# A change to a kernel

A Trainium2 kernel in Tile for eight cores. Each change is traced through the code before it is run; then its result is given, and at the end why.

## The inputs

From the reference program:

~~~python
D_MODEL = 2048
BATCH = 1
SEQ = 256
DEPTH = 1
CHUNK = 64
HEAD_DIM = 64
A_Q_HEADS = D_MODEL // 2 // HEAD_DIM
A_KV_HEADS = A_Q_HEADS // 8
A_GROUP = A_Q_HEADS // A_KV_HEADS
A_WINDOW = 128
A_WINDOW_CHUNKS = A_WINDOW // CHUNK
B_HEADS = D_MODEL // 2 // HEAD_DIM
B_LEFT_CHUNKS = 8
B_REL_CLIP = 256
T5_BUCKETS = 32
T5_MAX_DIST = 128
D_FF = -(-8 * D_MODEL // (3 * 256)) * 256
A_QW = A_Q_HEADS * HEAD_DIM
A_KVW = A_KV_HEADS * HEAD_DIM
B_W = B_HEADS * HEAD_DIM
IN_COLS = A_QW + 2 * A_KVW + 3 * B_W + 2 * D_MODEL
EPS = 1e-6
NEG = -1e30
kernel_name = 'hybrid_swa_sink_chunk_relbias_block'
_drawn_inputs = setup_float32
def setup_float32(seed: int = 0) -> dict:
    key = jax.random.key(0)
    ks = jax.random.split(key, 17)
    def nrm(k, shape, scale):
        return jax.random.normal(k, shape, jnp.float32) * scale
    return {
        'x': nrm(ks[0], (BATCH, SEQ, D_MODEL), 1.0),
        'norm_mix_g': 1.0 + nrm(ks[1], (DEPTH, D_MODEL), 0.02),
        'w_in': nrm(ks[2], (DEPTH, D_MODEL, IN_COLS), D_MODEL ** -0.5),
        'q_norm_a': 1.0 + nrm(ks[3], (DEPTH, HEAD_DIM), 0.02),
        'k_norm_a': 1.0 + nrm(ks[4], (DEPTH, HEAD_DIM), 0.02),
        'sink_a': nrm(ks[5], (DEPTH, A_Q_HEADS), 1.0),
        't5_bias': nrm(ks[6], (T5_BUCKETS, A_Q_HEADS), 0.3),
        'q_norm_b': 1.0 + nrm(ks[7], (DEPTH, HEAD_DIM), 0.02),
        'k_norm_b': 1.0 + nrm(ks[8], (DEPTH, HEAD_DIM), 0.02),
        'rel_bias_b': nrm(ks[9], (DEPTH, B_HEADS, 2 * B_REL_CLIP + 1), 0.3),
        'w_branch_a': nrm(ks[10], (DEPTH, A_QW, D_MODEL), A_QW ** -0.5),
        'w_branch_b': nrm(ks[11], (DEPTH, B_W, D_MODEL), B_W ** -0.5),
        'w_out': nrm(ks[12], (DEPTH, D_MODEL, D_MODEL), D_MODEL ** -0.5),
        'norm_ffn_g': 1.0 + nrm(ks[13], (DEPTH, D_MODEL), 0.02),
        'w_ffn_gate': nrm(ks[14], (DEPTH, D_MODEL, D_FF), D_MODEL ** -0.5),
        'w_ffn_up': nrm(ks[15], (DEPTH, D_MODEL, D_FF), D_MODEL ** -0.5),
        'w_ffn_down': nrm(ks[16], (DEPTH, D_FF, D_MODEL), D_FF ** -0.5),
    }
def setup_float32(seed=0):
    import zlib
    import numpy as np
    out = dict(_drawn_inputs(seed))
    spreads = {}
    factors = {'norm_mix_g': 8.0,
     'q_norm_a': 8.0,
     'k_norm_a': 8.0,
     'sink_a': 8.0,
     'q_norm_b': 8.0,
     'k_norm_b': 8.0,
     'norm_ffn_g': 3.788}
    for name, (base, spread) in spreads.items():
        noise = np.random.default_rng([zlib.crc32(name.encode()), seed]).standard_normal(out[name].shape)
        drawn = base * np.exp(spread * noise) if base else spread * noise
        out[name] = __import__('jax').numpy.asarray(drawn.astype(out[name].dtype))
    for name, factor in factors.items():
        out[name] = (out[name] * factor).astype(out[name].dtype)
    return out
def setup_inputs():
    return {k: jnp.asarray(v).astype(jnp.bfloat16) for k, v in setup_float32(0).items()}
~~~

## The kernel

This version passes the check below.

~~~python
import ml_dtypes
import numpy as np
import concourse.bass as bass
from concourse import mybir
AX = ("core_a", "core_b", "hbm")
BF = mybir.dt.bfloat16
F16 = mybir.dt.float16
F32 = mybir.dt.float32
I32 = mybir.dt.int32
ALU = mybir.AluOpType
ACT = mybir.ActivationFunctionType
XY = mybir.AxisListType
ET = mybir.EngineType
EPS = 1e-6
NEG = -1e30
def input_shard_spec():
    return {
        "w_branch_a": (None, None, AX),
        "w_branch_b": (None, None, AX),
        "w_out": (None, None, AX),
        "w_ffn_gate": (None, None, AX),
        "w_ffn_up": (None, None, AX),
        "w_ffn_down": (None, None, AX),
        "norm_ffn_g": (None, AX),
    }
def _bucket_onehot():
    rel = np.arange(-256, 128)
    nb, max_exact = 16, 8
    ret = (rel > 0).astype(np.int32) * nb
    n = np.abs(rel)
    large = max_exact + (
        np.log(np.maximum(n, 1) / max_exact) / np.log(128 / max_exact) * (nb - max_exact)
    ).astype(np.int32)
    large = np.minimum(large, nb - 1)
    b = ret + np.where(n < max_exact, n, large)
    return (b[None, :] == np.arange(32)[:, None]).astype(ml_dtypes.bfloat16)
def _masks():
    m = np.zeros((2, 128, 256), np.float32)
    m[0, :64, 192:] = NEG
    m[1, :64, 192:] = NEG
    m[1, :64, :64] = NEG
    m[1, 64:, :128] = NEG
    return m[:, ::-1].astype(ml_dtypes.bfloat16)
def kernel(tc, ins, outs):
    nc = tc.nc
    PE, DVE, AC, PL, SP = nc.tensor, nc.vector, nc.scalar, nc.gpsimd, nc.sync
    G = [list(range(8))]
    out = outs[0]
    eye = np.eye(128, dtype=np.float32)
    c_ident = nc.inline_tensor(
        np.concatenate([eye, eye[::-1]], 1).astype(ml_dtypes.bfloat16), name="c_ident"
    )
    c_onehot = nc.inline_tensor(_bucket_onehot(), name="c_onehot")
    c_masks = nc.inline_tensor(_masks(), name="c_masks")
    fl = np.zeros((8, 2), np.float32)
    fl[:4, 0] = 1.0
    fl[4:, 1] = 1.0
    c_flags = nc.inline_tensor(fl, name="c_flags")
    e_dram = nc.dram_tensor("e_dram", [4, 384], BF)
    def ids(e):
        pid = e.partition_id()
        a = pid // 4
        g = pid % 4
        return pid, a, g
    def within(v, lo, hi):
        return nc.s_assert_within(
            v, lo, hi,
            skip_runtime_bounds_check_because="one of the two terms is always zero: pid // 4 is 0 or 1",
        )
    sp_pid, sp_a, sp_g = ids(SP)
    offq = 1280 + sp_g * 256 - sp_a * 1280
    offk = (1 - sp_a) * (1280 + sp_g * 256) + 1024
    offv = (1 - sp_a) * (2304 + sp_g * 256) + 1024
    dv_pid, dv_a, dv_g = ids(DVE)
    win = ins["w_in"][0].rearrange("(k p) n -> p k n", p=128)
    x = ins["x"][0].rearrange("(t p) d -> p t d", p=128)
    sb = tc.sbuf_pool(name="sb", bufs=1)
    tmp = tc.sbuf_pool(name="tmp", bufs=2)
    ps = tc.psum_pool(name="ps", bufs=1)
    with sb as sb, tmp as tmp, ps as ps, tc.manual_schedule(engines={ET.PE, ET.SP, ET.DVE, ET.Activation}):
        def bank(tag="acc", dt=F32, shape=None, bufs=None):
            return ps.tile(
                shape or [128, 512], dt, tag=tag, name=tag,
                bufs=bufs or {"acc": 4, "tp": 2, "pd": 2}[tag],
            )
        oT_all = sb.tile([128, 8, 2, 256], BF, name="oT_all")
        mT_all = sb.tile([128, 8, 2, 256], BF, name="mT_all")
        hT_all = sb.tile([128, 8, 2, 256], BF, name="hT_all")
        ss_all = sb.tile([128, 8, 2], F32, name="ss_all")
        act_all = sb.tile([128, 5, 8, 256], BF, name="act_all")
        acth_all = sb.tile([128, 9, 256], BF, name="acth_all")
        out_all = sb.tile([128, 2, 8, 256], BF, name="out_all")
        shared = [oT_all, mT_all, hT_all, ss_all, act_all, acth_all, out_all]
        zt = sb.tile([128, 256], BF, name="zt")
        DVE.memset(zt[:], 0.0)
        wz = bank()
        for i in range(18):
            PE.matmul(wz[:, 0:256], zt[:, 0:128], zt[:], start=True, stop=True)
        onesb = sb.tile([128, 1], BF, name="onesb")
        DVE.memset(onesb[:], 1.0)
        onesf = sb.tile([128, 128], F32, name="onesf")
        DVE.memset(onesf[:], 1.0)
        warm = sb.tile([128, 1], F32, name="warm")
        DVE.memset(warm[:], 0.0)
        ident2 = sb.tile([128, 256], BF, name="ident2")
        AC.dma_start(out=ident2[:], in_=c_ident[:, :])
        ident = ident2[:, 0:128]
        flip = ident2[:, 128:256]
        par = sb.tile([16, 128], BF, name="par")
        AC.dma_start(out=par[:], in_=ins["norm_mix_g"][0].rearrange("(k p) -> k p", p=128))
        oneh = sb.tile([32, 384], BF, name="oneh")
        AC.dma_start(out=oneh[:], in_=c_onehot[:, :])
        AC.activation(warm[:], warm[:], ACT.Exp)
        xs = sb.tile([128, 2, 2048], BF, name="xs", tag="xs")
        for j in range(4):
            SP.dma_start(
                out=xs[:, :, j * 512 : (j + 1) * 512], in_=x[:, :, j * 512 : (j + 1) * 512]
            )
        wqkv = sb.tile([128, 3, 16, 256], BF, name="wqkv", tag="wqkv")
        def load_sec(s, off, k, n=4):
            return SP.dma_start(
                out=wqkv[:, s, k : k + n, :], in_=win[:, k : k + n, bass.ds(off, 256)]
            )
        load_sec(0, offk, 0)
        load_sec(0, offk, 4)
        flags = sb.tile([128, 2], F32, name="flags")
        SP.dma_start(
            out=flags[:], in_=c_flags[bass.ds(sp_pid, 1), :].partition_broadcast(128)
        )
        t5s = sb.tile([32, 4], BF, name="t5s")
        SP.dma_start(out=t5s[:], in_=ins["t5_bias"][:, bass.ds(sp_g * 4, 4)])
        load_sec(0, offk, 8)
        rbs = sb.tile([4, 384], BF, name="rbs")
        SP.dma_start(out=rbs[:], in_=ins["rel_bias_b"][0, bass.ds(sp_g * 4, 4), 0:384])
        load_sec(0, offk, 12)
        load_sec(1, offq, 0)
        load_sec(1, offq, 4)
        par2 = sb.tile([6, 128], BF, name="par2")
        for i, n in enumerate(("q_norm_a", "k_norm_a", "q_norm_b", "k_norm_b")):
            src = ins[n][0:1, :]
            dup = bass.AP(src.tensor, src.offset, [[64, 1], [0, 2], [1, 64]])
            PL.dma_start(
                out=par2[2 + i : 3 + i, :].rearrange("o (r d) -> o r d", r=2), in_=dup
            )
        PL.dma_start(out=par2[0:2, :], in_=ins["norm_ffn_g"][0].rearrange("(k p) -> k p", p=128))
        hds, kos, vos = [], [], []
        for j in range(4):
            hds.append(DVE.snap(within((1 - dv_a) * j + dv_a * (dv_g // 2), 0, 3)))
            kos.append(DVE.snap(within((1 - dv_a) * (64 * j) + dv_a * (dv_g // 2) * 64, 0, 192)))
            vos.append(
                DVE.snap(within((1 - dv_a) * (64 * j) + dv_a * (128 + (dv_g // 2) * 64), 0, 192))
            )
        touch = sb.tile([128, 8], BF, name="touch")
        DVE.tensor_copy(touch[:], zt[:, bass.ds(kos[0], 8)])
        tp = bank("tp", BF, [128, 1024])
        PE.transpose(tp[:, 0:16], par[:, :], ident[0:16, 0:16])
        prm = sb.tile([128, 16], F32, name="prm")
        DVE.tensor_copy(prm[:], tp[:, 0:16])
        xT = sb.tile([128, 16, 256], F16, name="xT")
        ssx = sb.tile([128, 2, 4], F32, name="ssx")
        prmb = prm[:].rearrange("p (k o) -> p k o", o=1)
        for q in range(8):
            tp = bank(("tp", "pd", "acc", "tp")[q % 4], BF, [128, 1024])
            for i in range(2):
                k = 2 * q + i
                for t in range(2):
                    PE.transpose(
                        tp[:, i * 256 + t * 128 : i * 256 + t * 128 + 128],
                        xs[:, t, k * 128 : (k + 1) * 128], ident,
                    )
            if q % 2 == 0:
                DVE.tensor_tensor(
                    xT[:, 2 * q : 2 * q + 2, :],
                    tp[:, 0:512].rearrange("p (k r) -> p k r", k=2),
                    prmb[:, 2 * q : 2 * q + 2, :].to_broadcast([128, 2, 256]), ALU.mult,
                )
            else:
                for i in range(2):
                    k = 2 * q + i
                    AC.activation(
                        xT[:, k, :], tp[:, i * 256 : (i + 1) * 256], ACT.Copy, scale=prm[:, k : k + 1]
                    )
        def squares():
            for j in range(4):
                for t in range(2):
                    junk = tmp.tile([128, 512], BF, name="junk", tag="junk%d" % t)
                    xj = xs[:, t, j * 512 : (j + 1) * 512]
                    if t == 0:
                        AC.activation(junk[:], xj, ACT.Square, accum_out=ssx[:, t, j : j + 1])
                    else:
                        DVE.scalar_tensor_tensor(
                            junk[:], xj, 1.0, xj, ALU.mult, ALU.mult, accum_out=ssx[:, t, j : j + 1]
                        )
        def rsqrt(dst, z, n):
            y = dst
            DVE.tensor_scalar(
                y.bitcast(I32), z.bitcast(I32), -0.5, float(0x5F3759DF), ALU.mult, ALU.add
            )
            for _ in range(2):
                a = tmp.tile([128, n], F32, name="nwt", tag="nwt%d" % n)
                DVE.tensor_mul(a[:], y, y)
                DVE.scalar_tensor_tensor(a[:], a[:], -0.5, z, ALU.mult, ALU.mult)
                DVE.scalar_tensor_tensor(y, a[:], 1.5, y, ALU.add, ALU.mult)
        def sect(s):
            p = bank()
            def part(k0, k1):
                for k in range(k0, k1):
                    for t in range(2):
                        PE.matmul(
                            p[:, t * 256 : (t + 1) * 256], xT[:, k, t * 128 : (t + 1) * 128],
                            wqkv[:, s, k, :], start=(k == 0 and t == 0), stop=(k == 15),
                            skip_group_check=True,
                        )
            return p, part
        def rnorm(p, nm):
            sq = tmp.tile([128, 512], BF, name="sq")
            AC.activation(sq[:], p[:], ACT.Square)
            ssq = sb.tile([128, 2, 4], F32, name="ssq" + nm)
            DVE.reduce_sum(ssq[:], sq[:].rearrange("p (t h d) -> p t h d", t=2, h=4), XY.X)
            z = sb.tile([128, 2, 4], F32, name="z" + nm)
            DVE.scalar_tensor_tensor(
                z[:], ssq[:], 1.0 / 64,
                epsx[:].rearrange("p (t o) -> p t o", o=1).to_broadcast([128, 2, 4]),
                ALU.mult, ALU.add,
            )
            r = sb.tile([128, 2, 4], F32, name="r" + nm)
            rsqrt(r[:].rearrange("p t h -> p (t h)"), z[:].rearrange("p t h -> p (t h)"), 8)
            return r
        def transposed(src, nm, gain):
            tp = bank("tp", F16, [128, 1024])
            for c in range(2):
                for t in range(2):
                    PE.transpose(
                        tp[:, c * 256 + t * 128 : c * 256 + (t + 1) * 128],
                        src[:, t, c * 128 : (c + 1) * 128], identh[:],
                    )
            o = sb.tile([128, 2, 256], F16, name=nm)
            v = tp[:, 0:512].rearrange("p (c r) -> p c r", c=2)
            if gain is None:
                DVE.tensor_copy(o[:], v)
            else:
                DVE.tensor_scalar(o[:], v, gain, None, ALU.mult)
            return o
        pk, kpart = sect(0)
        kpart(0, 8)
        t5f = sb.tile([32, 4], BF, name="t5f")
        DVE.tensor_scalar(t5f[:], t5s[:], flags[0:32, 1:2], None, ALU.mult)
        selb = sb.tile([4, 4], BF, name="selb")
        DVE.tensor_scalar(selb[:], ident[0:4, 0:4], flags[0:4, 0:1], None, ALU.mult)
        ep = bank()
        PE.matmul(ep[0:4, 0:384], t5f[:], oneh[:], start=True, stop=False)
        PE.matmul(ep[0:4, 0:384], selb[:], rbs[:], start=False, stop=True)
        es = sb.tile([4, 384], BF, name="es")
        DVE.tensor_copy(es[:], ep[0:4, 0:384])
        squares()
        SP.dma_start(out=e_dram[:, :], in_=es[:])
        load_sec(1, offq, 8)
        load_sec(1, offq, 12)
        maskt = sb.tile([128, 256], BF, name="maskt")
        SP.dma_start(
            out=maskt[:],
            in_=c_masks[bass.ds(sp_a, 1), :, :].rearrange("o p c -> (o p) c"),
        )
        sinkb = sb.tile([128, 4], BF, name="sinkb")
        SP.dma_start(
            out=sinkb[:], in_=ins["sink_a"][0:1, bass.ds(sp_g * 4, 4)].partition_broadcast(128)
        )
        load_sec(2, offv, 0)
        ub = sb.tile([128, 4, 257], BF, name="ub")
        SP.dma_start(
            out=ub[:, :, 0:256], in_=bass.AP(e_dram, 1, [[1, 128], [384, 4], [1, 256]])
        )
        for k in range(4, 16, 4):
            load_sec(2, offv, k)
        wg = sb.tile([128, 2, 16, 256], BF, name="wg", tag="wg")
        for s in range(2):
            off = 4352 + 2048 * s + sp_pid * 256
            for k in range(0, 16, 8):
                SP.dma_start(out=wg[:, s, k : k + 8, :], in_=win[:, k : k + 8, bass.ds(off, 256)])
        xres = sb.tile([128, 2, 256], BF, name="xres")
        SP.dma_start(out=xres[:], in_=x[:, :, bass.ds(sp_pid * 256, 256)])
        wbr = sb.tile([128, 16, 256], BF, name="wbr")
        for i, n in enumerate(("w_branch_b", "w_branch_a")):
            SP.dma_start(
                out=wbr[:, i * 8 : i * 8 + 8, :],
                in_=ins[n][0].rearrange("(k p) n -> p k n", p=128),
            )
        tp = bank("tp", BF, [128, 1024])
        PE.transpose(tp[:, 0:6], par2[:, :], ident[0:6, 0:6])
        prm2 = sb.tile([128, 6], F32, name="prm2")
        DVE.tensor_copy(prm2[:], tp[:, 0:6])
        kpart(8, 16)
        identh = sb.tile([128, 128], F16, name="identh")
        DVE.tensor_copy(identh[:], ident)
        msx = sb.tile([128, 2], F32, name="msx")
        DVE.reduce_sum(msx[:], ssx[:], XY.X)
        zx = sb.tile([128, 2], F32, name="zx")
        DVE.tensor_scalar(zx[:], msx[:], 1.0 / 2048, EPS, ALU.mult, ALU.add)
        epsx = sb.tile([128, 2], F32, name="epsx")
        DVE.tensor_scalar(epsx[:], zx[:], EPS, None, ALU.mult)
        gq = sb.tile([128, 4], F32, name="gq")
        DVE.scalar_tensor_tensor(gq[:, 0:1], prm2[:, 2:3], 0.125, prm2[:, 3:4], ALU.mult, ALU.mult)
        DVE.scalar_tensor_tensor(gq[:, 1:2], prm2[:, 4:5], 0.125, prm2[:, 5:6], ALU.mult, ALU.mult)
        DVE.tensor_mul(gq[:, 2:3], gq[:, 0:1], flags[:, 1:2])
        DVE.scalar_tensor_tensor(
            gq[:, 3:4], gq[:, 1:2], flags[:, 0:1], gq[:, 2:3], ALU.mult, ALU.add
        )
        gf = sb.tile([128, 2], F32, name="gf")
        DVE.tensor_scalar(gf[:], prm2[:, 0:2], 0.5, None, ALU.mult)
        twoI = sb.tile([128, 128], BF, name="twoI")
        DVE.tensor_scalar(twoI[:], ident, 2.0, None, ALU.mult)
        pq, qpart = sect(1)
        rk = rnorm(pk, "k")
        ksel = sb.tile([128, 2, 4, 64], F16, name="ksel")
        pkv = pk[:].rearrange("p (t n) -> p t n", t=2)
        for j in range(4):
            DVE.tensor_tensor(
                ksel[:, :, j, :], pkv[:, :, bass.ds(kos[j], 64)],
                rk[:, :, bass.ds(hds[j], 1)].to_broadcast([128, 2, 64]), ALU.mult,
            )
        qpart(0, 16)
        rx = sb.tile([128, 2], F32, name="rx")
        rsqrt(rx[:], zx[:], 2)
        dg = sb.tile([128, 2, 128], F32, name="dg")
        for t in range(2):
            DVE.tensor_scalar(dg[:, t, :], ident, rx[:, t : t + 1], None, ALU.mult)
        for j in range(4):
            PL.tensor_tensor(ub[:, j, 0:256], ub[:, j, 0:256], maskt[:], ALU.add)
        negb = sb.tile([128, 1], F32, name="negb")
        DVE.tensor_scalar(negb[:], flags[:, 0:1], NEG, None, ALU.mult)
        DVE.tensor_scalar(
            ub[:, :, 256:257].rearrange("p j o -> p (j o)"), sinkb[:], flags[:, 1:2], negb[:, 0:1],
            ALU.mult, ALU.add,
        )
        pv, vpart = sect(2)
        vpart(0, 2)
        kT = transposed(ksel[:].rearrange("p t h d -> p t (h d)"), "kT", None)
        rq = rnorm(pq, "q")
        qn = sb.tile([128, 8, 64], F16, name="qn")
        DVE.tensor_tensor(
            qn[:], pq[:].rearrange("p (a d) -> p a d", d=64),
            rq[:].rearrange("p t (h o) -> p (t h) o", o=1).to_broadcast([128, 8, 64]), ALU.mult,
        )
        vpart(2, 11)
        psS = []
        for j in range(4):
            p = bank("acc" if j < 2 else "pd")
            PE.matmul(p[:, 0:129], flip, ub[:, j, 128:257], start=True, stop=False, skip_group_check=True)
            PE.matmul(p[:, 129:386], flip, ub[:, j, :], start=False, stop=False, skip_group_check=True)
            psS.append(p)
            if j == 1:
                vpart(11, 13)
        qT = transposed(qn[:].rearrange("p (t h) d -> p t (h d)", t=2), "qT", gq[:, 3:4])
        vpart(13, 16)
        for j in range(4):
            p = psS[j]
            b0, c = (j % 2) * 64, j // 2
            q_, k_ = qT[b0 : b0 + 64, c, :], kT[b0 : b0 + 64, c, :]
            PE.matmul(p[:, 0:128], q_[:, 0:128], k_[:, 0:128], start=False, stop=True, skip_group_check=True)
            PE.matmul(p[:, 129:385], q_[:, 128:256], k_, start=False, stop=True, skip_group_check=True)
        P, ls = [], []
        vn = sb.tile([128, 2, 256], BF, name="vn")
        for t in range(2):
            AC.activation(
                vn[:, t, :], pv[:, t * 256 : (t + 1) * 256], ACT.Copy, scale=rx[:, t : t + 1]
            )
        def soft1(j):
            p = psS[j]
            nm = tmp.tile([128, 2], F32, name="nm", bufs=4)
            DVE.reduce_max(nm[:, 1:2], p[:, 129:386], XY.X)
            DVE.reduce_max(nm[:, 0:1], p[:, 0:129], XY.X)
            DVE.tensor_scalar(nm[:], nm[:], -1.0, None, ALU.mult)
            pt = sb.tile([128, 386], BF, name="P%d" % j)
            l = tmp.tile([128, 2], F32, name="l", bufs=4)
            AC.activation(pt[:, 0:129], p[:, 0:129], ACT.Exp, bias=nm[:, 0:1], accum_out=l[:, 0:1])
            AC.activation(pt[:, 129:386], p[:, 129:386], ACT.Exp, bias=nm[:, 1:2], accum_out=l[:, 1:2])
            P.append(pt)
            ls.append(l)
        def soft2(j):
            pt, l = P[j], ls[j]
            ri = tmp.tile([128, 2], F32, name="ri", bufs=4)
            DVE.reciprocal(ri[:], l[:])
            DVE.tensor_scalar(pt[:, 0:128], pt[:, 0:128], ri[:, 0:1], None, ALU.mult)
            DVE.tensor_scalar(pt[:, 129:385], pt[:, 129:385], ri[:, 1:2], None, ALU.mult)
        vsel = sb.tile([128, 2, 4, 64], BF, name="vsel")
        th = sb.tile([128, 2, 2, 256], F32, name="th", tag="th")
        Rx = sb.tile([128, 256], F32, name="Rx")
        def gate(s, m):
            p = bank()
            def part(k0, k1):
                for k in range(k0, k1):
                    PE.matmul(
                        p[:, 0:256], wg[:, s, k, m * 128 : (m + 1) * 128], xT[:, k, :],
                        start=(k == 0), stop=(k == 15),
                    )
            def fin():
                DVE.tensor_tensor(th[:, s, m, :], p[:, 0:256], Rx[:], ALU.mult)
                AC.activation(th[:, s, m, :], th[:, s, m, :], ACT.Tanh, scale=0.5)
            return part, fin
        PT = []
        def ptrans(j):
            tp = bank("tp", BF, [128, 1024])
            for i, o in enumerate((0, 129, 257)):
                PE.transpose(tp[:, i * 128 : (i + 1) * 128], P[j][:, o : o + 128], ident)
            o = sb.tile([128, 384], BF, name="PT%d" % j)
            DVE.tensor_copy(o[:], tp[:, 0:384])
            PT.append(o)
        oT = sb.tile([128, 2, 256], BF, name="oT")
        def attnv(c):
            po = bank()
            for jj in range(2):
                j = 2 * c + jj
                o_ = po[jj * 64 : jj * 64 + 64, :]
                PE.matmul(o_[:, 0:128], vsel[:, 0, j, :], PT[j][:, 0:128], start=True, stop=True)
                PE.matmul(o_[:, 128:256], vsel[:, 0, j, :], PT[j][:, 128:256], start=True, stop=False)
                PE.matmul(o_[:, 128:256], vsel[:, 1, j, :], PT[j][:, 256:384], start=False, stop=True)
            return DVE.tensor_copy(oT[:, c, :], po[:, 0:256])
        cc_cm = tc.collective(
            replica_groups=G, shared_outs=[t[:] for t in shared], sems=20
        )
        with cc_cm as cc:
            nsem = [0]
            def bcast(dst, src, pat):
                s = cc.sems[nsem[0]]
                nsem[0] += 1
                n = cc.remote_dma_broadcast_einops(dst, src, remote_sem=s, repeat=pat)
                cc.wait_inc(s, n, acquire=[dst])
            g00, f00 = gate(0, 0)
            soft1(0)
            soft1(1)
            g00(0, 8)
            pr = bank()
            for t in range(2):
                PE.matmul(pr[:, t * 128 : (t + 1) * 128], onesf[:], dg[:, t, :], start=True, stop=True)
            DVE.tensor_copy(Rx[:], pr[:, 0:256])
            g00(8, 16)
            soft2(0)
            soft1(2)
            for j in range(4):
                DVE.tensor_copy(vsel[:, :, j, :], vn[:, :, bass.ds(vos[j], 64)])
            ptrans(0)
            soft2(1)
            soft1(3)
            g10, f10 = gate(1, 0)
            g10(0, 6)
            ptrans(1)
            soft2(2)
            g10(6, 10)
            attnv(0)
            bcast(oT_all[:, :, 0, :], oT[:, 0, :], "R p r -> S p R r")
            f00()
            g10(10, 16)
            ptrans(2)
            soft2(3)
            g01, f01 = gate(0, 1)
            g01(0, 6)
            ptrans(3)
            g01(6, 9)
            o_done = attnv(1)
            bcast(oT_all[:, :, 1, :], oT[:, 1, :], "R p r -> S p R r")
            f10()
            g01(9, 16)
            f01()
            g11, f11 = gate(1, 1)
            g11(0, 16)
            f11()
            def after(dma, inst):
                tc.add_manual_dep(
                    dma.ins, inst.ins.name,
                    mybir.DependencyInfo(mybir.DependencyClass.Sync, mybir.DependencyReason.DATA),
                    reason="exchange goes into the DMA queues before the later weights",
                )
            wo = sb.tile([128, 16, 256], BF, name="wo", tag="xs")
            wor = ins["w_out"][0].rearrange("(k p) n -> p k n", p=128)
            gr = ins["w_ffn_gate"][0].rearrange("(k p) n -> p k n", p=128)
            ur = ins["w_ffn_up"][0].rearrange("(k p) n -> p k n", p=128)
            for k in range(0, 16, 8):
                SP.dma_start(out=wo[:, k : k + 8, :], in_=wor[:, k : k + 8, :])
            wgt0 = sb.tile([128, 16, 256], BF, name="wgt0")
            wmid = sb.tile([128, 16, 768], BF, name="wmid")
            wup1 = sb.tile([128, 16, 384], BF, name="wup1", tag="wg")
            def load_wgt0(k):
                return SP.dma_start(out=wgt0[:, k : k + 4, :], in_=gr[:, k : k + 4, 0:256])
            after(load_wgt0(0), o_done)
            mT = sb.tile([128, 2, 256], BF, name="mT")
            for m in range(2):
                pb, pa = bank(), bank()
                def br(p, lo, c, first, last):
                    for i in range(4):
                        PE.matmul(
                            p[:, 0:256], wbr[:, (lo + i) * 2 + c, m * 128 : (m + 1) * 128],
                            oT_all[:, lo + i, c, :], start=(first and i == 0), stop=(last and i == 3),
                        )
                br(pb, 0, 0, True, False)
                br(pa, 4, 0, True, False)
                br(pa, 4, 1, False, True)
                br(pb, 0, 1, False, True)
                tb = tmp.tile([128, 256], F32, name="tb")
                ta = tmp.tile([128, 256], F32, name="ta")
                DVE.scalar_tensor_tensor(ta[:], th[:, 0, m, :], 1.0, pa[:, 0:256], ALU.add, ALU.mult)
                DVE.scalar_tensor_tensor(tb[:], th[:, 1, m, :], 1.0, pb[:, 0:256], ALU.add, ALU.mult)
                m_done = DVE.tensor_add(mT[:, m, :], ta[:], tb[:])
                bcast(mT_all[:, :, m, :], mT[:, m, :], "R p r -> S p R r")
                if m == 0:
                    after(load_wgt0(4), m_done)
                else:
                    after(load_wgt0(8), m_done)
                    load_wgt0(12)
            hg = sb.tile([128, 2, 256], BF, name="hg")
            hhi = sb.tile([128, 2, 256], BF, name="hhi")
            hlo = sb.tile([128, 2, 256], BF, name="hlo")
            sqh = sb.tile([128, 2, 256], BF, name="sqh")
            ph = [bank(), bank()]
            for m in range(2):
                for t in range(2):
                    PE.matmul(
                        ph[m][:, t * 128 : (t + 1) * 128], xres[:, t, m * 128 : (m + 1) * 128], twoI[:],
                        start=(t == 0), stop=False, skip_group_check=True,
                    )
            for half in range(2):
                for m in range(2):
                    for c in range(8):
                        PE.matmul(
                            ph[m][:, 0:256], wo[:, c * 2 + half, m * 128 : (m + 1) * 128],
                            mT_all[:, c, half, :], start=False, stop=(half == 1 and c == 7),
                            skip_group_check=True,
                        )
            for m in range(2):
                h_done = DVE.tensor_scalar(
                    hg[:, m, :], ph[m][:, 0:256], gf[:, m : m + 1], None, ALU.mult
                )
                bcast(hT_all[:, :, m, :], hg[:, m, :], "R p r -> S p R r")
                AC.activation(sqh[:, m, :], ph[m][:, 0:256], ACT.Square, scale=0.5)
                AC.copy(hhi[:, m, :], ph[m][:, 0:256])
            pss = bank()
            for t in range(2):
                for m in range(2):
                    PE.matmul(
                        pss[:, t : t + 1], sqh[:, m, t * 128 : (t + 1) * 128], onesb[:, 0:1],
                        start=(m == 0), stop=(m == 1),
                    )
            ssl = sb.tile([128, 2], F32, name="ssl")
            DVE.tensor_copy(ssl[:], pss[:, 0:2])
            bcast(ss_all[:], ssl[:], "R p t -> S p R t")
            for m in range(2):
                DVE.tensor_sub(hlo[:, m, :], ph[m][:, 0:256], hhi[:, m, :])
            for k in range(0, 16, 4):
                d = SP.dma_start(out=wmid[:, k : k + 4, 320:768], in_=gr[:, k : k + 4, 256:704])
                if k == 0:
                    after(d, h_done)
            for k in range(0, 16, 4):
                SP.dma_start(out=wmid[:, k : k + 4, 0:320], in_=ur[:, k : k + 4, 0:320])
            for k in range(0, 16, 4):
                SP.dma_start(out=wup1[:, k : k + 4, :], in_=ur[:, k : k + 4, 320:704])
            pds = []
            for t in range(2):
                pd = bank("pd")
                pds.append(pd)
                for m in range(2):
                    for i, h_ in enumerate((hhi, hlo)):
                        PE.matmul(
                            pd[:, m * 128 : (m + 1) * 128], h_[:, m, t * 128 : (t + 1) * 128], ident,
                            start=(i == 0 and m == 0), stop=False, skip_group_check=True,
                        )
            wd = sb.tile([128, 44, 256], BF, name="wd", tag="wqkv")
            wdf = ins["w_ffn_down"][0].rearrange("(c r) n -> c r n", r=704)
            def load_wd(part):
                if part == 0:
                    for c in range(8):
                        SP.dma_start(
                            out=wd[:, c * 5 : c * 5 + 2, :],
                            in_=wdf[c, 0:256].rearrange("(i p) n -> p i n", p=128),
                        )
                    for par_ in range(2):
                        SP.dma_start(
                            out=wd[par_ * 64 : par_ * 64 + 64, 40:44, :],
                            in_=ins["w_ffn_down"][0].rearrange("(s q r) n -> q r s n", q=2, r=704)[
                                par_, 256:320
                            ],
                        )
                else:
                    for c in range(8):
                        SP.dma_start(
                            out=wd[:, c * 5 + 2 : c * 5 + 5, :],
                            in_=wdf[c, 320:704].rearrange("(i p) n -> p i n", p=128),
                        )
            zh = sb.tile([128, 2], F32, name="zh")
            ssh = sb.tile([128, 2], F32, name="ssh")
            DVE.reduce_sum(ssh[:], ss_all[:].rearrange("p r t -> p t r"), XY.X)
            DVE.tensor_scalar(zh[:], ssh[:], 1.0 / 2048, EPS, ALU.mult, ALU.add)
            rh = sb.tile([128, 2], F32, name="rh")
            rsqrt(rh[:], zh[:], 2)
            Rh = sb.tile([128, 256], F32, name="Rh")
            dh = sb.tile([128, 2, 128], F32, name="dh")
            for t in range(2):
                DVE.tensor_scalar(dh[:, t, :], ident, rh[:, t : t + 1], None, ALU.mult)
            def proj(jobs, order):
                ps_, n = [j_[0] for j_ in jobs], len(order)
                cnt = 0
                for grp in order:
                    for p, w, c0 in jobs:
                        for i, (c, half) in enumerate(grp):
                            PE.matmul(
                                p[:, 0:256], w[:, c * 2 + half, c0 : c0 + 128], hT_all[:, c, half, :],
                                start=(cnt == 0 and i == 0), stop=(cnt == n - 1 and i == len(grp) - 1),
                            )
                    cnt += 1
            by_half = [[(c, h) for c in range(8)] for h in range(2)]
            by_chunk = [[(c, h) for c in (2 * q, 2 * q + 1) for h in range(2)] for q in range(4)]
            whole = [[(c, h) for h in range(2) for c in range(8)]]
            def silu(p, nm, lo=0):
                a = tmp.tile([128, 256], F32, name="pg")
                t_ = tg[:, nm, :]
                DVE.tensor_tensor(a[lo:], p[lo:, 0:256], Rh[lo:], ALU.mult)
                AC.activation(t_[lo:], a[lo:], ACT.Tanh, scale=0.5)
                PL.tensor_tensor(a[lo:], a[lo:], Rh[lo:], ALU.mult)
                DVE.scalar_tensor_tensor(t_[lo:], t_[lo:], 1.0, a[lo:], ALU.add, ALU.mult)
                return t_
            tg = sb.tile([128, 6, 256], F32, name="tg", tag="th")
            def finish_act(m, a, pu_):
                at = sb.tile([128, 256], BF, name="act%d" % m)
                d = DVE.tensor_tensor(at[:], pu_[:, 0:256], a, ALU.mult)
                bcast(act_all[:, m, :, :], at[:], "R p r -> S p R r")
                return d
            pg0, pg1 = bank(), bank()
            proj([(pg0, wgt0, 0), (pg1, wgt0, 128)], by_half)
            prh = bank()
            for t in range(2):
                PE.matmul(
                    prh[:, t * 128 : (t + 1) * 128], onesf[:], dh[:, t, :], start=True, stop=True
                )
            DVE.tensor_copy(Rh[:], prh[:, 0:256])
            a0, a1 = silu(pg0, 0), silu(pg1, 1)
            pg2, pg3, pg4 = bank(), bank(), bank()
            proj([(pg2, wmid, 384), (pg3, wmid, 512), (pg4, wmid, 640)], by_chunk)
            a2, a3, a4 = silu(pg2, 2), silu(pg3, 3), silu(pg4, 4)
            pu0, pu1, px = bank(), bank(), bank()
            proj([(pu0, wmid, 0), (pu1, wmid, 128), (px, wmid, 256)], by_chunk)
            finish_act(0, a0, pu0)
            finish_act(1, a1, pu1)
            load_wd(0)
            ax = silu(px, 5, 64)
            ath = sb.tile([64, 256], BF, name="acth")
            DVE.tensor_tensor(ath[:], px[0:64, 0:256], ax[64:128], ALU.mult)
            bcast(acth_all[0:64, 1:9, :], ath[:], "R p r -> S p R r")
            bcast(acth_all[64:128, 0:8, :], ath[:], "R p r -> S p R r")
            load_wd(1)
            for m, a in ((2, a2), (3, a3), (4, a4)):
                pu_ = bank()
                proj([(pu_, wup1, (m - 2) * 128)], whole)
                finish_act(m, a, pu_)
            for t in range(2):
                pd = pds[t]
                ra = slice(t * 128, (t + 1) * 128)
                seq = [(act_all[:, i, c, ra], c * 5 + i) for i in range(2) for c in range(8)]
                seq += [(acth_all[:, 1 + 2 * s, ra], 40 + s) for s in range(4)]
                seq += [(act_all[:, i, c, ra], c * 5 + i) for i in range(2, 5) for c in range(8)]
                for n, (l_, w_) in enumerate(seq):
                    PE.matmul(
                        pd[:, 0:256], l_, wd[:, w_, :], start=False, stop=(n == 43), skip_group_check=True
                    )
                ot = sb.tile([128, 256], BF, name="ot%d" % t)
                AC.activation(ot[:], pd[:, 0:256], ACT.Copy, scale=0.5)
                step = 128 if t == 0 else 32
                for r0 in range(0, 128, step):
                    rr = slice(r0, r0 + step)
                    bcast(out_all[rr, t, :, :], ot[rr, :], "R p n -> S p R n")
                for r0 in range(0, 128, step):
                    rr = slice(r0, r0 + step)
                    (AC if t == 1 and (r0 // step) % 2 else SP).dma_start(
                        out=out[0, t * 128 + r0 : t * 128 + r0 + step, :],
                        in_=out_all[rr, t, :, :].rearrange("p r n -> p (r n)"),
                    )
~~~

## The check

Each version is built for the chip and then run in the instruction-level simulator with its race detector on. The run must end, and the outputs must be finite and agree with the reference within bounds. A version can fail by a data race, a semaphore race, a deadlock, NaN or inf, wrong values, a read of memory that it has not written, or a refusal by the build. The simulator fills memory that was never written with NaN and refuses most reads of bytes that still belong to an earlier tile. Tile gives a tile its slot at its first write; tiles of one tag take their slots in the order in which the code first writes them, while other ready work may be reordered; a deadlock over slots is found when the kernel is built.

## Change 1, to the kernel above

~~~diff
--- before.py
+++ after.py
@@ -72,6 +72,7 @@
     offk = (1 - sp_a) * (1280 + sp_g * 256) + 1024
     offv = (1 - sp_a) * (2304 + sp_g * 256) + 1024
     dv_pid, dv_a, dv_g = ids(DVE)
+    pl_pid, pl_a, pl_g = ids(PL)
     win = ins["w_in"][0].rearrange("(k p) n -> p k n", p=128)
     x = ins["x"][0].rearrange("(t p) d -> p t d", p=128)
     sb = tc.sbuf_pool(name="sb", bufs=1)
@@ -94,7 +95,7 @@
         zt = sb.tile([128, 256], BF, name="zt")
         DVE.memset(zt[:], 0.0)
         wz = bank()
-        for i in range(18):
+        for i in range(13):
             PE.matmul(wz[:, 0:256], zt[:, 0:128], zt[:], start=True, stop=True)
         onesb = sb.tile([128, 1], BF, name="onesb")
         DVE.memset(onesb[:], 1.0)
@@ -148,7 +149,7 @@
             hds.append(DVE.snap(within((1 - dv_a) * j + dv_a * (dv_g // 2), 0, 3)))
             kos.append(DVE.snap(within((1 - dv_a) * (64 * j) + dv_a * (dv_g // 2) * 64, 0, 192)))
             vos.append(
-                DVE.snap(within((1 - dv_a) * (64 * j) + dv_a * (128 + (dv_g // 2) * 64), 0, 192))
+                PL.snap(within((1 - pl_a) * (64 * j) + pl_a * (128 + (pl_g // 2) * 64), 0, 192))
             )
         touch = sb.tile([128, 8], BF, name="touch")
         DVE.tensor_copy(touch[:], zt[:, bass.ds(kos[0], 8)])
@@ -243,16 +244,16 @@
             return o
         pk, kpart = sect(0)
         kpart(0, 8)
+        squares()
         t5f = sb.tile([32, 4], BF, name="t5f")
-        DVE.tensor_scalar(t5f[:], t5s[:], flags[0:32, 1:2], None, ALU.mult)
+        PL.tensor_scalar(t5f[:], t5s[:], flags[0:32, 1:2], None, ALU.mult)
         selb = sb.tile([4, 4], BF, name="selb")
-        DVE.tensor_scalar(selb[:], ident[0:4, 0:4], flags[0:4, 0:1], None, ALU.mult)
+        PL.tensor_scalar(selb[:], ident[0:4, 0:4], flags[0:4, 0:1], None, ALU.mult)
         ep = bank()
         PE.matmul(ep[0:4, 0:384], t5f[:], oneh[:], start=True, stop=False)
         PE.matmul(ep[0:4, 0:384], selb[:], rbs[:], start=False, stop=True)
         es = sb.tile([4, 384], BF, name="es")
         DVE.tensor_copy(es[:], ep[0:4, 0:384])
-        squares()
         SP.dma_start(out=e_dram[:, :], in_=es[:])
         load_sec(1, offq, 8)
         load_sec(1, offq, 12)
@@ -291,7 +292,7 @@
         DVE.tensor_copy(prm2[:], tp[:, 0:6])
         kpart(8, 16)
         identh = sb.tile([128, 128], F16, name="identh")
-        DVE.tensor_copy(identh[:], ident)
+        PL.tensor_copy(identh[:], ident)
         msx = sb.tile([128, 2], F32, name="msx")
         DVE.reduce_sum(msx[:], ssx[:], XY.X)
         zx = sb.tile([128, 2], F32, name="zx")
@@ -299,16 +300,24 @@
         epsx = sb.tile([128, 2], F32, name="epsx")
         DVE.tensor_scalar(epsx[:], zx[:], EPS, None, ALU.mult)
         gq = sb.tile([128, 4], F32, name="gq")
-        DVE.scalar_tensor_tensor(gq[:, 0:1], prm2[:, 2:3], 0.125, prm2[:, 3:4], ALU.mult, ALU.mult)
-        DVE.scalar_tensor_tensor(gq[:, 1:2], prm2[:, 4:5], 0.125, prm2[:, 5:6], ALU.mult, ALU.mult)
-        DVE.tensor_mul(gq[:, 2:3], gq[:, 0:1], flags[:, 1:2])
-        DVE.scalar_tensor_tensor(
+        PL.tensor_scalar(gq[:, 0:1], prm2[:, 2:3], 0.125, prm2[:, 3:4], ALU.mult, ALU.mult)
+        PL.tensor_scalar(gq[:, 1:2], prm2[:, 4:5], 0.125, prm2[:, 5:6], ALU.mult, ALU.mult)
+        PL.tensor_tensor(gq[:, 2:3], gq[:, 0:1], flags[:, 1:2], ALU.mult)
+        PL.tensor_scalar(
             gq[:, 3:4], gq[:, 1:2], flags[:, 0:1], gq[:, 2:3], ALU.mult, ALU.add
         )
         gf = sb.tile([128, 2], F32, name="gf")
-        DVE.tensor_scalar(gf[:], prm2[:, 0:2], 0.5, None, ALU.mult)
+        PL.tensor_scalar(gf[:], prm2[:, 0:2], 0.5, None, ALU.mult)
         twoI = sb.tile([128, 128], BF, name="twoI")
-        DVE.tensor_scalar(twoI[:], ident, 2.0, None, ALU.mult)
+        PL.tensor_scalar(twoI[:], ident, 2.0, None, ALU.mult)
+        negb = sb.tile([128, 1], F32, name="negb")
+        PL.tensor_scalar(negb[:], flags[:, 0:1], NEG, None, ALU.mult)
+        PL.tensor_scalar(
+            ub[:, :, 256:257].rearrange("p j o -> p (j o)"), sinkb[:], flags[:, 1:2], negb[:, 0:1],
+            ALU.mult, ALU.add,
+        )
+        for j in range(4):
+            PL.tensor_tensor(ub[:, j, 0:256], ub[:, j, 0:256], maskt[:], ALU.add)
         pq, qpart = sect(1)
         rk = rnorm(pk, "k")
         ksel = sb.tile([128, 2, 4, 64], F16, name="ksel")
@@ -319,19 +328,6 @@
                 rk[:, :, bass.ds(hds[j], 1)].to_broadcast([128, 2, 64]), ALU.mult,
             )
         qpart(0, 16)
-        rx = sb.tile([128, 2], F32, name="rx")
-        rsqrt(rx[:], zx[:], 2)
-        dg = sb.tile([128, 2, 128], F32, name="dg")
-        for t in range(2):
-            DVE.tensor_scalar(dg[:, t, :], ident, rx[:, t : t + 1], None, ALU.mult)
-        for j in range(4):
-            PL.tensor_tensor(ub[:, j, 0:256], ub[:, j, 0:256], maskt[:], ALU.add)
-        negb = sb.tile([128, 1], F32, name="negb")
-        DVE.tensor_scalar(negb[:], flags[:, 0:1], NEG, None, ALU.mult)
-        DVE.tensor_scalar(
-            ub[:, :, 256:257].rearrange("p j o -> p (j o)"), sinkb[:], flags[:, 1:2], negb[:, 0:1],
-            ALU.mult, ALU.add,
-        )
         pv, vpart = sect(2)
         vpart(0, 2)
         kT = transposed(ksel[:].rearrange("p t h d -> p t (h d)"), "kT", None)
@@ -341,6 +337,11 @@
             qn[:], pq[:].rearrange("p (a d) -> p a d", d=64),
             rq[:].rearrange("p t (h o) -> p (t h) o", o=1).to_broadcast([128, 8, 64]), ALU.mult,
         )
+        rx = sb.tile([128, 2], F32, name="rx")
+        rsqrt(rx[:], zx[:], 2)
+        dg = sb.tile([128, 2, 128], F32, name="dg")
+        for t in range(2):
+            PL.tensor_scalar(dg[:, t, :], ident, rx[:, t : t + 1], None, ALU.mult)
         vpart(2, 11)
         psS = []
         for j in range(4):
@@ -364,6 +365,9 @@
             AC.activation(
                 vn[:, t, :], pv[:, t * 256 : (t + 1) * 256], ACT.Copy, scale=rx[:, t : t + 1]
             )
+        vsel = sb.tile([128, 2, 4, 64], BF, name="vsel")
+        for j in range(4):
+            PL.tensor_copy(vsel[:, :, j, :], vn[:, :, bass.ds(vos[j], 64)])
         def soft1(j):
             p = psS[j]
             nm = tmp.tile([128, 2], F32, name="nm", bufs=4)
@@ -382,7 +386,6 @@
             DVE.reciprocal(ri[:], l[:])
             DVE.tensor_scalar(pt[:, 0:128], pt[:, 0:128], ri[:, 0:1], None, ALU.mult)
             DVE.tensor_scalar(pt[:, 129:385], pt[:, 129:385], ri[:, 1:2], None, ALU.mult)
-        vsel = sb.tile([128, 2, 4, 64], BF, name="vsel")
         th = sb.tile([128, 2, 2, 256], F32, name="th", tag="th")
         Rx = sb.tile([128, 256], F32, name="Rx")
         def gate(s, m):
@@ -407,7 +410,7 @@
             PT.append(o)
         oT = sb.tile([128, 2, 256], BF, name="oT")
         def attnv(c):
-            po = bank()
+            po = bank("pd")
             for jj in range(2):
                 j = 2 * c + jj
                 o_ = po[jj * 64 : jj * 64 + 64, :]
@@ -426,43 +429,38 @@
                 n = cc.remote_dma_broadcast_einops(dst, src, remote_sem=s, repeat=pat)
                 cc.wait_inc(s, n, acquire=[dst])
             g00, f00 = gate(0, 0)
-            soft1(0)
-            soft1(1)
-            g00(0, 8)
+            g10, f10 = gate(1, 0)
+            for j in range(4):
+                soft1(j)
+            g00(0, 16)
             pr = bank()
             for t in range(2):
                 PE.matmul(pr[:, t * 128 : (t + 1) * 128], onesf[:], dg[:, t, :], start=True, stop=True)
-            DVE.tensor_copy(Rx[:], pr[:, 0:256])
-            g00(8, 16)
+            AC.copy(Rx[:], pr[:, 0:256])
+            g10(0, 16)
             soft2(0)
-            soft1(2)
-            for j in range(4):
-                DVE.tensor_copy(vsel[:, :, j, :], vn[:, :, bass.ds(vos[j], 64)])
+            soft2(1)
+            g01, f01 = gate(0, 1)
+            g01(0, 8)
             ptrans(0)
-            soft2(1)
-            soft1(3)
-            g10, f10 = gate(1, 0)
-            g10(0, 6)
+            soft2(2)
+            g01(8, 12)
             ptrans(1)
-            soft2(2)
-            g10(6, 10)
+            soft2(3)
+            g01(12, 14)
             attnv(0)
             bcast(oT_all[:, :, 0, :], oT[:, 0, :], "R p r -> S p R r")
-            f00()
-            g10(10, 16)
             ptrans(2)
-            soft2(3)
-            g01, f01 = gate(0, 1)
-            g01(0, 6)
+            g01(14, 16)
             ptrans(3)
-            g01(6, 9)
+            g11, f11 = gate(1, 1)
+            g11(0, 3)
             o_done = attnv(1)
             bcast(oT_all[:, :, 1, :], oT[:, 1, :], "R p r -> S p R r")
+            f00()
             f10()
-            g01(9, 16)
             f01()
-            g11, f11 = gate(1, 1)
-            g11(0, 16)
+            g11(3, 16)
             f11()
             def after(dma, inst):
                 tc.add_manual_dep(
@@ -482,49 +480,51 @@
             def load_wgt0(k):
                 return SP.dma_start(out=wgt0[:, k : k + 4, :], in_=gr[:, k : k + 4, 0:256])
             after(load_wgt0(0), o_done)
+            for k in range(4, 16, 4):
+                load_wgt0(k)
             mT = sb.tile([128, 2, 256], BF, name="mT")
+            pba = [(bank(), bank()) for m in range(2)]
+            def br(m, which, lo, c, first, last):
+                for i in range(4):
+                    PE.matmul(
+                        pba[m][which][:, 0:256], wbr[:, (lo + i) * 2 + c, m * 128 : (m + 1) * 128],
+                        oT_all[:, lo + i, c, :], start=(first and i == 0), stop=(last and i == 3),
+                    )
             for m in range(2):
-                pb, pa = bank(), bank()
-                def br(p, lo, c, first, last):
-                    for i in range(4):
-                        PE.matmul(
-                            p[:, 0:256], wbr[:, (lo + i) * 2 + c, m * 128 : (m + 1) * 128],
-                            oT_all[:, lo + i, c, :], start=(first and i == 0), stop=(last and i == 3),
-                        )
-                br(pb, 0, 0, True, False)
-                br(pa, 4, 0, True, False)
-                br(pa, 4, 1, False, True)
-                br(pb, 0, 1, False, True)
+                br(m, 0, 0, 0, True, False)
+                br(m, 1, 4, 0, True, False)
+            for m in range(2):
+                br(m, 1, 4, 1, False, True)
+                br(m, 0, 0, 1, False, True)
+                pb, pa = pba[m]
                 tb = tmp.tile([128, 256], F32, name="tb")
                 ta = tmp.tile([128, 256], F32, name="ta")
                 DVE.scalar_tensor_tensor(ta[:], th[:, 0, m, :], 1.0, pa[:, 0:256], ALU.add, ALU.mult)
                 DVE.scalar_tensor_tensor(tb[:], th[:, 1, m, :], 1.0, pb[:, 0:256], ALU.add, ALU.mult)
                 m_done = DVE.tensor_add(mT[:, m, :], ta[:], tb[:])
                 bcast(mT_all[:, :, m, :], mT[:, m, :], "R p r -> S p R r")
-                if m == 0:
-                    after(load_wgt0(4), m_done)
-                else:
-                    after(load_wgt0(8), m_done)
-                    load_wgt0(12)
+            def load_gb(k):
+                return SP.dma_start(out=wmid[:, k : k + 4, 320:768], in_=gr[:, k : k + 4, 256:704])
+            after(load_gb(0), m_done)
+            load_gb(4)
             hg = sb.tile([128, 2, 256], BF, name="hg")
             hhi = sb.tile([128, 2, 256], BF, name="hhi")
             hlo = sb.tile([128, 2, 256], BF, name="hlo")
             sqh = sb.tile([128, 2, 256], BF, name="sqh")
-            ph = [bank(), bank()]
+            ph = [bank("tp", F32, [128, 512]), bank("tp", F32, [128, 512])]
             for m in range(2):
                 for t in range(2):
                     PE.matmul(
                         ph[m][:, t * 128 : (t + 1) * 128], xres[:, t, m * 128 : (m + 1) * 128], twoI[:],
                         start=(t == 0), stop=False, skip_group_check=True,
                     )
-            for half in range(2):
-                for m in range(2):
-                    for c in range(8):
-                        PE.matmul(
-                            ph[m][:, 0:256], wo[:, c * 2 + half, m * 128 : (m + 1) * 128],
-                            mT_all[:, c, half, :], start=False, stop=(half == 1 and c == 7),
-                            skip_group_check=True,
-                        )
+            for m, half, cs in ((0, 0, range(8)), (1, 0, range(3)), (0, 1, range(8)), (1, 0, range(3, 8)), (1, 1, range(8))):
+                for c in cs:
+                    PE.matmul(
+                        ph[m][:, 0:256], wo[:, c * 2 + half, m * 128 : (m + 1) * 128],
+                        mT_all[:, c, half, :], start=False, stop=(half == 1 and c == 7),
+                        skip_group_check=True,
+                    )
             for m in range(2):
                 h_done = DVE.tensor_scalar(
                     hg[:, m, :], ph[m][:, 0:256], gf[:, m : m + 1], None, ALU.mult
@@ -544,10 +544,8 @@
             bcast(ss_all[:], ssl[:], "R p t -> S p R t")
             for m in range(2):
                 DVE.tensor_sub(hlo[:, m, :], ph[m][:, 0:256], hhi[:, m, :])
-            for k in range(0, 16, 4):
-                d = SP.dma_start(out=wmid[:, k : k + 4, 320:768], in_=gr[:, k : k + 4, 256:704])
-                if k == 0:
-                    after(d, h_done)
+            after(load_gb(8), h_done)
+            load_gb(12)
             for k in range(0, 16, 4):
                 SP.dma_start(out=wmid[:, k : k + 4, 0:320], in_=ur[:, k : k + 4, 0:320])
             for k in range(0, 16, 4):
@@ -634,7 +632,7 @@
             pg2, pg3, pg4 = bank(), bank(), bank()
             proj([(pg2, wmid, 384), (pg3, wmid, 512), (pg4, wmid, 640)], by_chunk)
             a2, a3, a4 = silu(pg2, 2), silu(pg3, 3), silu(pg4, 4)
-            pu0, pu1, px = bank(), bank(), bank()
+            pu0, pu1, px = bank("tp", F32, [128, 512]), bank("tp", F32, [128, 512]), bank()
             proj([(pu0, wmid, 0), (pu1, wmid, 128), (px, wmid, 256)], by_chunk)
             finish_act(0, a0, pu0)
             finish_act(1, a1, pu1)
~~~

### Trace

1. The hunks, in diff order.
 - `ids(PL)` adds the core id on GpSimd, and the warm-up matmuls fall from 18 to 13. The `vos` registers move from DVE to PL.
 - `squares()` moves before `t5f`. `t5f`, `selb`, `identh`, `gq`, `gf`, `twoI`, `negb`, column 256 of `ub`, `dg` and `vsel` move to PL. The `ub` mask adds move earlier, and `rx`/`dg` later.
 - `attnv` takes tag `pd` in place of `acc`. The gate/softmax/transposes section is reordered, and `Rx` is copied by ScalarE.
 - `wgt0` loads run together. The four branch banks are allocated together. `load_gb` fills `wmid[..., 320:768]` in two pairs of DMAs.
 - `ph` and `pu0`, `pu1` move to tag `tp`, and the `ph` matmuls are reordered.

2. Operands on the new engine. The Trainium skill's GPSIMD page says GpSimd cannot touch PSUM. `t5s`, `flags`, `ident`, `prm2`, `sinkb`, `ub`, `rx`, `vn` and `maskt` are all `sb.tile`; `prm2` is itself the evacuation of `tp` by DVE. No moved operand is in PSUM, and `Rx`, whose source `pr` is PSUM, went to `AC.copy`.

3. Does the rewritten `gq` compute the same? `tensor_scalar(gq[:, 0:1], prm2[:, 2:3], 0.125, prm2[:, 3:4], mult, mult)` is q·0.125·k, as before. Column 3 is `gq1*flags0 + gq2`, with both pointer scalars F32. `sinkb*flags1 + negb` keeps its form, also with two F32 pointers. The values agree.

4. Writers before readers. `negb` is written before the `ub` column that uses it. The mask adds touch 0:256 and the sink column 256, which are disjoint. Both precede the `flip` matmuls that read `ub`. `rx` comes after `qn` but before `vn`, which scales by it. `vsel` is now declared right after `vn`. `dg` is read by the `pr` matmuls later in the code.

5. Could GpSimd wait in a circle? `ub` on PL needs the DMA from `e_dram`, which needs `es`, which needs the `ep` matmul, which needs `t5f` and `selb` on PL. Those two need only `t5s`, `flags` and `ident`, loaded earlier. The chain runs forwards. `squares()` now precedes the `es` copy on DVE, and reads only `xs`.

6. Registers: `vos` is snapped from `pl_a`, `pl_g` and used only in `PL.tensor_copy(vsel...)`, the same engine. For a=0 the values are 0, 64, 128, 192; for a=1 they are 128 or 192. Each 64-wide slice ends by 256. `hds` and `kos` stay on DVE with DVE ids.

7. Tag `acc`, 4 slots, in first-write order: `wz`, two from the q loop, `pk`, `ep`, `pq`, `pv`, `psS0`, `psS1`, `g00`, `pr`, `g10`, `g01`, `g11`, then four branch banks. At `psS0`/`psS1`, `pk` is freed by `ksel` and `ep` by `es`, so live are `pq`, `pv` plus two. `g00` follows `qn`, which frees `pq`. `pr` follows `vn`, which frees `pv`. `g10` needs a `psS` slot, freed by the `soft1` exps; these wait only for PE work already issued. `g01` takes the other.

8. Does `g11(0, 3)` find a slot? It is issued on PE before `attnv(1)`, while `f00()` is on DVE after `attnv(1)`'s copy. Live then: `g00`, `g10`, `g01`. If `g11` were bound to `g00`'s slot, PE would wait on `f00`, which sits behind `oT` on DVE, which waits on PE: a cycle. But slots come from a free pool at first write, and `pr` was released by `AC.copy(Rx[:], pr[:, 0:256])`. That copy needs only the `pr` matmuls and the exps before it on ScalarE. `g11` takes `pr`'s slot; four live, four slots.

9. That count depends on `attnv` not using `acc`. `po = bank("pd")`: the two slots held `psS2`, `psS3`, read out by `soft1(2)`, `soft1(3)`, now all before `g00(0, 16)` in the code. `po` 0 and 1 fit, and `oT` copies release them before `pds` are written.

10. Tag `tp`, 2 slots of 2 KiB: 1024×2 B and 512×4 B are both one bank. `kT`, `qT`, then `PT0..3`: `ptrans(2)` needs PT0's copy. DVE order is `soft2(0)`, `soft2(1)`, PT0, `soft2(2)`, PT1, `soft2(3)`, oT, PT2, PT3, oT. PE order is ptrans 0, 1, attnv 0, ptrans 2, 3, attnv 1. Of the PE items, each DVE item waits only for earlier ones. `ph0`, `ph1` follow the PT copies; `pu0`, `pu1` follow `hlo`, the last reader of `ph`.

11. Later `acc`: the branch banks need `g00..g11`, all read by `f00..f11` earlier on DVE. `pss` needs a branch bank, freed by `ta`/`tb`. `pg0`, `pg1`, `prh` follow the `ta`/`tb` reads, `pg2..4` the `ssl`, `Rh` and `silu` reads, and `px` and three `pu_` the `silu` reads; the load is lower than before, since `pu0`, `pu1` left.

12. Accumulation in `ph`: the skill's PSUM page says a start clears the bank's bits, and a later write without it overwrites where clear. `start=(t == 0)` first, then `t=1` lands on clear columns, then weights add. The tuple loop gives m=0: half 0 c 0..7, half 1 c 0..7; m=1: half 0 c 0..2 then 3..7, half 1 c 0..7. That is 16 terms each, with stop last. Branch sums: each of four banks gets first start at c=0 and four + four terms.

13. Softmax buffers: `nm`, `l`, `ri` have `bufs=4`, so running all four `soft1` before any `soft2` holds four of each.

14. Weights: `wgt0` gets k=0, 4, 8, 12. `load_gb` gets 0, 4, 8, 12, so columns 320:768 are complete. `after(load_gb(0), m_done)` waits on DVE work needing `wbr`, already issued on SP; `h_done` needs `wo`, also earlier. The removed dependencies served queue order only, by the stated reason string: `wgt0` has its own tag and no earlier occupant.

15. Semaphores: broadcasts remain 2 + 2 + 2 + 1 + 5 + 2 + 5 = 19 against `sems=20`, one semaphore each. Their order among themselves is unchanged. How `cc` issues and waits internally is not printed; oT's broadcast depends on `vsel` from PL, which is earlier dataflow.

16. Weighing: no illegal operand, missing term or unordered access was found. The riskiest new place is `g11(0, 3)` ahead of `attnv(1)`, closed by `AC.copy(Rx[:], pr[:, 0:256])` freeing a slot and by `po = bank("pd")`. The forecast is that the version passes, with a residual risk of a slot deadlock there or in GpSimd's own ordering.

Verdict before the run: it passes the check (chance of passing: 82 in 100).

### Result

The version passed the check.

## Why change 1 passed

A near version deadlocked:

~~~text
concourse.bass_interp.DeadlockException: Deadlock detected!
Tile acc_647 (needed by I-648, InstMatmult from kernel.py::417) is waiting for a slot of tag 'acc' (without tag= or offset=, a tile's tag is its name) of pool 'ps' (bufs=4); all of that tag's slots are held by acc_506, acc_507, acc_584, acc_643.
If the tiles on a line above must be live at the same time, raise bufs= for their tag or give some of them another tag.
Core 0, ins I-649, InstMatmult from kernel.py::418 deadlocked waiting for instruction I-648, InstMatmult from kernel.py::417 to start in instruction I-649
[cut]
~~~

From that version to this one:

~~~diff
--- before.py
+++ after.py
@@ -411,5 +411,5 @@
         oT = sb.tile([128, 2, 256], BF, name="oT")
         def attnv(c):
-            po = bank()
+            po = bank("pd")
             for jj in range(2):
                 j = 2 * c + jj
~~~

The four `acc` slots could most easily have run out at `attnv(1)`. The line that keeps them sufficient is `po = bank("pd")`.

Before it, `g11(0, 3)` has already made its first write. `g00`, `g10`, `g01` and `g11` are then all live: `f00()`, `f10()` and `f01()` come later on DVE, after the copy `DVE.tensor_copy(oT[:, c, :], po[:, 0:256])`, and `g11` is unfinished until `g11(3, 16)`.

With `po` on `pd`, the slots of `psS[2]` and `psS[3]` serve it. Their readers in `soft1(2)` and `soft1(3)` come earlier in the order.

The near version differs only in `po = bank()`. Its message says `acc_647` waits for a slot held by `acc_506`, `acc_507`, `acc_584` and `acc_643`. By the hunk header, line 417 is the first matmul of `attnv`. The message gives only ids, but with one id per tile and per instruction in code order, and two for the broadcast of `oT[:, 0, :]`, the count from `g00` at 506 lands on all of them: `g10` 507, `g01` 584, `g11` 643 and `po` of `attnv(1)` 647. The three numbers 644 to 646 fit the three matmuls of `g11(0, 3)`.

No holder can be freed. The first reader due, `f00()`, sits on DVE behind the `oT` copy, which needs `po`, and PE stays at I-648. The rule is that a tile needs a free slot of its tag at its first write. The message shows it; `manual_schedule` and the code order fix who waits.

The trace in hindsight. The forecast was right. Step 9 decided it: "That count depends on `attnv` not using `acc`", with step 8 giving the four live gates (`g00`, `g10`, `g01`, `g11`) and the DVE order behind them.

Recounts agree: 19 broadcasts against `sems=20`, 16 weight terms per `ph` bank, 14 tiles from `wz` to `g11` in step 7's list. No step's conclusion is false. Step 13 is loosely worded: `ri` is first written in `soft2`, so before any `soft2` only `nm` and `l` can be live, and `bufs=4` covers them.

Step 15 rested on unprinted internals of `cc`. The pass settles, for the checker, step 8's question about `g11`'s slot and step 16's remaining doubt over GpSimd's ordering. It settles nothing about the chip.

To carry over. When an edit keeps more accumulators of one PSUM tag live and delays their readers, count the live tiles of that tag at each later first write, and check that some holder's reader does not sit, on its engine's queue, behind work that needs the new tile.
